# Transformer layers with stick-breaking, latent and memory attention over 1024 tokens

A Trainium2 kernel in raw Bass, and a series of changes to it. Each change is traced through the code, then its result is given.

The residual stays in SBUF as `R`, and SP streams weight chunks into the two slots of `WST`. ScalarE rounds each chunk into `WH`, GpSimd writes the remainder to `WL`, and TensorE multiplies by both. Each attention head has eight query tiles: `scores` fills the PSUM bank pair t % 2, `prob` and `probs` turn it into weights in `SC[:, t % 4]`, `transpose_p` moves them through banks 4 and 5, `hi_tile` copies them to `HH`, `lo_half` writes the remainder to `HL`, and `values` accumulates in banks 6 and 7. `heads_of` emits the heads in order on every engine, the middle ones in a loop. Counting semaphores such as `s_done`, `e_done`, `p_done`, `th_done` and `tl_done` carry all ordering between engines.

## The inputs

The reference program's inputs, by name, type and shape:

~~~text
x: float32 [1, 1024, 1024]
c: float32 [1, 1024]
a_mod_w: float32 [1, 1024, 3072]
a_mod_b: float32 [1, 3072]
a_norm_g: float32 [1, 1024]
a_w_in: float32 [1, 1024, 4096]
a_conv_w: float32 [1, 3, 1024]
a_w_out: float32 [1, 1024, 1024]
kv_mod_w: float32 [1024, 2048]
kv_mod_b: float32 [2048]
kv_norm_g: float32 [1024]
w_kv: float32 [1024, 2048]
b_mod_w: float32 [1, 1024, 3072]
b_mod_b: float32 [1, 3072]
b_norm_g: float32 [1, 1024]
b_w_qz: float32 [1, 1024, 2048]
b_w_out: float32 [1, 1024, 1024]
final_norm_g: float32 [1024]
mem_2: float32 [1, 256, 1024]
positions_2: int32 [1, 1024]
norm_g_l0_2: float32 [1024]
w_in_l0_2: float32 [1024, 1952]
q_norm_g_l0_2: float32 [384]
kv_norm_g_l0_2: float32 [256]
w_uq_l0_2: float32 [384, 1152]
w_ukv_l0_2: float32 [256, 1536]
mem_norm_g_l0_2: float32 [1024]
w_mem_kv_l0_2: float32 [1024, 512]
w_out_l0_2: float32 [1024, 1024]
norm_g_l1_2: float32 [1024]
w_in_l1_2: float32 [1024, 2048]
w_fnet_l1_2: float32 [4, 192, 192]
mem_norm_g_l1_2: float32 [1024]
w_mem_kv_l1_2: float32 [1024, 512]
w_out_l1_2: float32 [1024, 1024]
final_norm_g_2: float32 [1024]
~~~

## The kernel

This version passes the check below. Parts that the changes do not touch are left out, as marked.

~~~python
import math
from contextlib import ExitStack
import numpy as np
import concourse.bass as bass
import concourse.mybir as mybir
F32 = mybir.dt.float32
F32R = mybir.dt.float32r
I32 = mybir.dt.int32
ALU = mybir.AluOpType
ACT = mybir.ActivationFunctionType
AX = mybir.AxisListType
P = 128
D = 1024
KT = D // P
TOK = 1024
HALF = 512
EPS = 1e-6
HEAD = 64
SB_HEADS = 16
MLA_HEADS = 12
ROPE = 32
RH = ROPE // 2
MEM_HEADS = 4
N_MEM = 256
Q_LORA_T = 3
KV_LORA_T = 2
GATE0 = 8
L0_COLS = [0, 128, 256, 384, 512, 640, 672, 800] + [928 + P * j for j in range(8)]
STAGES = [("a_in", 32), ("a_out", 8), ("kv", 16), ("qz", 16), ("b_out", 8), ("l0", 16),
          ("uq", 9), ("ukv", 12), ("mem", 4), ("l0_out", 8)]
FIRST = {}
# ... lines 32 to 35 left out
CHUNKS = _n
COUNT = dict(STAGES)
KTILES = {"uq": Q_LORA_T, "ukv": KV_LORA_T}
VECTORS = [("c", 8), ("a_b", 24), ("kv_b", 16), ("b_b", 24), ("a_g", 8), ("kv_g", 8), ("b_g", 8),
           ("f1_g", 8), ("l0_g", 8), ("q_g", 3), ("ckv_g", 2), ("mem_g", 8), ("f2_g", 8),
           ("conv", 24), ("freq", 1)]
COL = {}
_n = 0
for _name, _count in VECTORS:
    COL[_name] = _n
    _n += _count
NVEC = _n
TWO_PI = 2.0 * math.pi
C1 = 6.28125
C2 = float(np.float32(np.round((TWO_PI - C1) * 2.0 ** 23) / 2.0 ** 23))
C3 = TWO_PI - C1 - C2
MAGIC = 1.5 * 2.0 ** 23
PI_F = float(np.nextafter(np.float32(math.pi), np.float32(0)))
SLOT_W = TOK + 4
LOOP = True
def repeat(eng, first, end, body):
    if LOOP and end - first > 1:
        with eng.Fori(first, end) as i:
            body(i)
    else:
        for i in range(first, end):
            body(i)
def build(nc, wall, vecs, xT, mod_a, mod_rest, pos, memT, out):
    ctx = ExitStack()
    def sb(name, shape, dt=F32):
        return ctx.enter_context(nc.sbuf_tensor(name, shape, dt))
    def sem(name):
        return ctx.enter_context(nc.semaphore(name))
    def dram(name, shape):
        return nc.dram_tensor(name, shape, F32, kind="Internal").ap()
# ... lines 71 to 82 left out
    with ctx:
        R = sb("R", [P, KT * TOK])
        HH = sb("HH", [P, KT * TOK], F32R)
        HL = sb("HL", [P, KT * TOK], F32R)
        WST = sb("WST", [P, 2, D])
        WH = sb("WH", [P, 2, D], F32R)
        WL = sb("WL", [P, 2, D], F32R)
        ACC = sb("ACC", [P, 6, TOK])
        XS = sb("XS", [P, 3, TOK])
        SC = sb("SC", [P, 4, SLOT_W])
        QH = sb("QH", [P, 2, TOK], F32R)
        QL = sb("QL", [P, 2, TOK], F32R)
        VV = sb("VV", [P, TOK], F32R)
        VS = sb("VS", [P, 2, TOK], F32R)
        IDF = sb("IDF", [P, P])
        IDR = sb("IDR", [P, P], F32R)
        ONE = sb("ONE", [P, P])
        LATER = sb("LATER", [P, P])
        VEC = sb("VEC", [P, NVEC])
        CS = sb("CS", [P, KT])
        MOD = sb("MOD", [P, 64])
        GS = sb("GS", [P, 24])
        SM = sb("SM", [P, 4, 8])
        COLS = sb("COLS", [P, 8, 4])
        PS = ctx.enter_context(nc.psum_tensor("PS", [P, 8, HALF], F32))
# ... lines 108 to 130 left out
        tab_seq = sem("tab_seq")
        tab_stored = sem("tab_stored")
        sin_done = sem("sin_done")
        rope_seq = sem("rope_seq")
        cs_loaded = sem("cs_loaded")
        mem_loaded = sem("mem_loaded")
        qk_hi = sem("qk_hi")
        qk_lo = sem("qk_lo")
        s_done = sem("s_done")
        m_done = sem("m_done")
        nb_done = sem("nb_done")
        e_done = sem("e_done")
        rc_done = sem("rc_done")
        p_done = sem("p_done")
        scan_done = sem("scan_done")
        tr_done = sem("tr_done")
        th_done = sem("th_done")
        tl_done = sem("tl_done")
        av_done = sem("av_done")
        ob_done = sem("ob_done")
        oo_done = sem("oo_done")
        out_ready = sem("out_ready")
        x_loaded = [sem(f"x_loaded{i}") for i in range(8)]
        w_loaded = [sem(f"w_loaded{i}") for i in range(2)]
        xs_loaded = [sem(f"xs_loaded{i}") for i in range(3)]
# ... lines 156 to 160 left out
        def rk(k):
            return R[:, bass.ds(k * TOK, TOK)]
        def hk(h, k, n=TOK):
            return h[:, k * TOK:k * TOK + n]
        def two(ap):
            return ap.rearrange("p (a b) -> p a b", a=2)
        def chunk_psum(par, ntok=TOK):
            return PS[:, 2 * par:2 * par + 2, :] if ntok == TOK else PS[:, 2 * par, 0:ntok]
        def like(ap, ntok=TOK):
            return two(ap) if ntok == TOK else ap
        def vcol(name, k=0, n=1):
            return VEC[:, COL[name] + k:COL[name] + k + n]
        def work(s, n=TOK):
            return SC[:, s, 0:n]
        def xs(s, n=TOK, rows=P):
            return XS[0:rows, s, 0:n]
        def tiles(t):
            return t.rearrange("(m p) n -> m p n", p=P)
        def mem_tile(k):
            return ACC[:, 4 + k // 4, (k % 4) * N_MEM:(k % 4 + 1) * N_MEM]
        def wall_at(g):
            return wall[bass.ds(g, 1)].rearrange("a p n -> (a p) n")
        XSN = {}
        at = [0, 0, 0]
        def plan(stage, slots, dmas=None):
            for n, s in enumerate(slots):
                at[s] += 16 * (dmas[n] if dmas else 1)
                XSN[stage, n] = (s, at[s])
# ... lines 189 to 200 left out
        def xs_count(stage, n0, per, i):
            s, c = XSN[stage, n0]
            if (stage, n0 + per) not in XSN:
                return s, c
            return s, c + (XSN[stage, n0 + per][1] - c) * i
# ... lines 206 to 225 left out
        ES_END = tuple(es)
        G0 = {"b_out": 0, "l0_out": 64}
        TABLE_STEPS = 18
        ROPE_STEPS = 6
        class Pass:
            def __init__(self, name, heads, rows, causal, scale, nk):
                self.name, self.heads, self.rows, self.causal = name, heads, rows, causal
                self.scale, self.nk, self.stacked = scale, nk, rows == HEAD
                self.nkt = [(t + 1 if causal else nk // P) for t in range(8)]
                self.halves = [(n + 3) // 4 for n in self.nkt]
                self.vsteps = (nk // P + 3) // 4
                self.before = [sum(self.halves[:t]) for t in range(8)]
                self.per = sum(self.halves)
        sbk = Pass("sb", SB_HEADS, HEAD, True, 1.0 / math.sqrt(HEAD), TOK)
        mla = Pass("mla", MLA_HEADS, HEAD + ROPE, False, 1.0 / math.sqrt(HEAD + ROPE), TOK)
        mmx = Pass("memory", MEM_HEADS, HEAD, False, 1.0 / math.sqrt(HEAD), N_MEM)
        heads = th = tl = soft = 0
        for a in (sbk, mla, mmx):
            a.head0, a.th0, a.tl0, a.soft0 = heads, th, tl, soft
            heads += a.heads
            th += a.heads * a.per
            tl += a.heads * (a.per + a.vsteps)
            soft += 0 if a.causal else 8 * a.heads
        def th_count(a, h, t, half):
            return a.th0 + h * a.per + a.before[t] + half + 1
        def tl_count(a, h, t, half, last=False):
            n = a.tl0 + h * (a.per + a.vsteps) + a.vsteps + a.before[t] + half + 1
            return n + (a.vsteps if t == 7 and not last else 0)
        def v_count(a, h, step, first=False):
            if first:
                return a.tl0 + step + 1
            return a.tl0 + (h - 1) * (a.per + a.vsteps) + a.vsteps + a.before[7] + step + 1
        def heads_of(eng, a, body):
            body(0, 0, True, False)
            body(1, 1, False, False)
            def pair(i):
                for j in range(2):
                    body(2 * i + j, j, False, False)
            repeat(eng, 1, a.heads // 2 - 1, pair)
            body(a.heads - 2, 0, False, False)
            body(a.heads - 1, 1, False, True)
        def keys_by_queries(H, a, t, half):
            lo, hi = 4 * half, min(a.nkt[t], 4 * half + 4)
            hf, q = t // 4, (t % 4) * P
            v = H[:, 4096 * hf:4096 * hf + 4096].rearrange("p (k q) -> p k q", q=HALF)
            return v[:, lo:hi, q:q + P], hi - lo
        def v_parity(a, step, j, first=False):
            if first:
                return (a.tl0 + step) % 2
            odd = (a.per + a.vsteps) % 2
            return (a.tl0 + odd * (1 - j) + a.vsteps + a.before[7] + step) % 2
        def parity(a, t, half, j=0, last=False):
            odd = (a.per + a.vsteps) % 2
            extra = a.vsteps if t == 7 and not last else 0
            return (a.tl0 + odd * j + a.vsteps + a.before[t] + half + extra) % 2
        block = ctx.enter_context(nc.Block())
        @block.sync
        def _(sp):
            def xs_load(slot, dst, src):
                sp.dma_start(dst, src).then_inc(xs_loaded[slot], 16)
            def load_chunk(g, par):
                sp.wait_ge(w_lo, g - 1)
                sp.dma_start(WST[:, par, :], wall_at(g)).then_inc(w_loaded[par], 16)
            def stream(first, end):
                if (end - first) % 2:
                    load_chunk(first, first % 2)
                    first += 1
                def pair(i):
                    for j in range(2):
                        load_chunk(first + 2 * i + j, (first + j) % 2)
                repeat(sp, 0, (end - first) // 2, pair)
# ... lines 297 to 310 left out
                def mod_tile(i):
                    slot, _ = XSN["mod_rest", i]
                    if first and i < 3:
                        sp.wait_ge(tab_stored, 32)
                    else:
                        sp.wait_ge(mod_acc, 16 + 6 * c + i - 2)
                    xs_load(slot, xs(slot),
                            mod_rest[bass.ds(6 * c + i, 1)].rearrange("a p n -> (a p) n"))
# ... lines 319 to 339 left out
            def rows(t, r, n):
                return t[bass.ds(r, n), :]
            def load_head(a, h):
                g = 3 * (a.head0 + h)
                sp.wait_ge(qk_lo, g - 2 if not (isinstance(h, int) and h == 0) else g)
                if a is mla:
                    xs_load(0, XS[0:HEAD, 0, :], rows(q2_d, HEAD * h, HEAD))
# ... lines 347 to 368 left out
            def store_out(a, h, hf, row0, dst):
                sp.wait_ge(oo_done, 2 * (a.head0 + h) + hf + 1)
                sp.dma_start(dst[bass.ds(row0 + HEAD * h, HEAD), hf * HALF:(hf + 1) * HALF],
                             ACC[0:HEAD, 2 + hf, 0:HALF]).then_inc(o_stored[hf], 16)
            def attend(a, dst, row0):
                load_head(a, 0)
                def head(h, j, first, last):
                    if not last:
                        load_head(a, h + 1)
                    if not first:
                        store_out(a, h - 1, 1, row0, dst)
                    store_out(a, h, 0, row0, dst)
                heads_of(sp, a, head)
                store_out(a, a.heads - 1, 1, row0, dst)
            def load_product(stage, name, product, gate0, gate_d, stored):
                for s in range(2):
                    sp.wait_ge(o_stored[s], 16 * stored)
                for k in range(8):
                    if k >= 2:
                        sp.wait_ge(t_ready, T0[name] + k - 1)
                    sp.dma_start(work(k % 2), gate_d[gate0 + k]).then_inc(gate_loaded[k % 2], 16)
                    if k >= 3:
                        sp.wait_ge(h_ready, H0[name] + k - 2)
                    xs_load(k % 3, xs(k % 3), product[k * P:(k + 1) * P, :])
# ... lines 393 to 440 left out
        def _(pool):
# ... lines 442 to 449 left out
            def lo_chunk(g, par):
                pool.wait_ge(w_hi, g + 1)
                gp.tensor_tensor(WL[:, par, :], WST[:, par, :], WH[:, par, :].bitcast(F32),
                                 ALU.subtract).then_inc(w_lo, 1)
            def lo_chunks(first, end):
                if (end - first) % 2:
                    lo_chunk(first, first % 2)
                    first += 1
                def pair(i):
                    for j in range(2):
                        lo_chunk(first + 2 * i + j, (first + j) % 2)
                repeat(pool, 0, (end - first) // 2, pair)
# ... lines 462 to 485 left out
            def lo_heads(a):
                lo_head(a, 0, 0)
                heads_of(pool, a, lambda h, j, first, last:
                         None if last else lo_head(a, h + 1, 1 - j))
# ... lines 490 to 498 left out
        def _(act):
            sc = nc.scalar
            def stage(name, bodies, round_next=True):
                g0, n = FIRST[name], COUNT[name]
                def step(body, m, j, half, last):
                    g, par = g0 + m, (g0 + j) % 2
                    if round_next or not last:
                        act.wait_ge(w_loaded[1 - par], 16 * (half + par + 1))
                        act.wait_ge(chunk_done, g)
                        sc.activation(WH[:, 1 - par, :], WST[:, 1 - par, :], ACT.Copy)\
                            .then_inc(w_hi, 1)
                    body(m, j, g, par)
                begin = 0
                for end, body in bodies:
                    def pair(i, last=False):
                        for j in range(2):
                            step(body, 2 * i + j, j, (g0 + j) // 2 + i, last and j == 1)
                    pairs = end // 2
                    tail = end == n and n % 2 == 0
                    if begin == 0:
                        pair(0)
                        begin = 1
                    repeat(act, begin, pairs - tail, pair)
                    if tail:
                        pair(pairs - 1, True)
                    begin = pairs
                if n % 2:
                    step(body, n - 1, 0, (g0 + n - 1) // 2, True)
            def first_chunk(g):
                act.wait_ge(w_loaded[g % 2], 16 * (g // 2 + 1))
                sc.activation(WH[:, g % 2, :], WST[:, g % 2, :], ACT.Copy).then_inc(w_hi, 1)
            def store_chunk(name, dst, func=ACT.Copy, ntok=TOK):
                def body(m, j, g, par):
                    act.wait_ge(chunk_done, g + 1)
                    act.wait_ge(es_stored[j], ES0[name][j] + 8 * (m - j))
                    sc.activation(like(work(j, ntok), ntok), chunk_psum(par, ntok), func)\
                        .then_inc(psum_freed, 1)
                    act.wait_ge(psum_freed, g + 1)
                    act.dma_start(dst[bass.ds(m, 1)].rearrange("a p n -> (a p) n"),
                                  work(j, ntok)).then_inc(es_stored[j], 16)
                return body
            def squares(name, k, src, ntok=TOK):
                act.wait_ge(acc_done, SQ[name][2] + k)
                sc.activation(work(k % 2, ntok), src, ACT.Square).then_inc(sq_done, 1)
            def rstd(name):
                act.wait_ge(stat_dve, 2 * STAT[name] + 2)
                sc.activation(SM[:, 2, :], SM[:, 1, :], ACT.Sqrt).then_inc(stat_act, 1)
            def hi_tiles(name, kts, src, shift=None, ntok=TOK, xs_stage=None, t_wait=True):
                for k in range(kts):
                    if t_wait:
# ... lines 549 to 554 left out
                    if shift is None:
                        sc.activation(hk(HH, k, ntok), src(k), ACT.Copy).then_inc(hi_ready, 1)
                    else:
                        sc.activation(hk(HH, k, ntok), src(k), ACT.Identity, bias=shift(k))\
                            .then_inc(hi_ready, 1)
            act.wait_ge(vec_loaded, 16)
            sc.activation(CS[:], vcol("c", 0, 8), ACT.Silu).then_inc(silu_c, 1)
            for k in range(8):
                act.wait_ge(x_loaded[k], 16)
# ... lines 564 to 573 left out
            def a_in(c):
                for i in range(4):
                    g, par = 4 * c + i, i % 2
                    act.wait_ge(w_loaded[1 - par], 16 * (2 * c + (i + 1) // 2 + 1))
                    act.wait_ge(chunk_done, g)
                    sc.activation(WH[:, 1 - par, :], WST[:, 1 - par, :], ACT.Copy).then_inc(w_hi, 1)
                    if i == 0:
                        act.wait_ge(chunk_done, g + 1)
# ... lines 582 to 589 left out
            repeat(act, 1, 8, a_in)
            hi_tiles("a_out", 8, lambda k: xs(k % 3), xs_stage="y", t_wait=False)
            def out_squares(stat):
                def body(m, j, g, par):
                    act.wait_ge(psum_freed, g + 1)
                    act.wait_ge(acc_done, SQ[stat][2] + m)
                    sc.activation(work(j), rk(m), ACT.Square).then_inc(sq_done, 1)
                return body
            stage("a_out", [(8, out_squares("kv"))])
# ... lines 599 to 602 left out
            stage("qz", [(8, store_chunk("qz", tiles(qz_d))),
                         (16, store_chunk("qz", tiles(qz_d), ACT.Silu))], round_next=False)
            def hi_head(a, h, j, which):
                n = 3 * h + which
                s, c = xs_count(a.name, which, 3, h)
                act.wait_ge(xs_loaded[s], c)
                if which == 2:
                    if not (isinstance(h, int) and h == 0):
                        act.wait_ge(tr_done, v_count(a, h - 1, a.vsteps - 1,
                                                     isinstance(h, int) and h == 1))
                    sc.activation(VV[:, 0:a.nk], xs(2, a.nk), ACT.Copy).then_inc(qk_hi, 1)
                    return
                if not (isinstance(h, int) and h < 2):
                    act.wait_ge(s_done, 8 * (a.head0 + h - 1))
                r = P if a.stacked else a.rows
                if which == 0:
                    sc.activation(QH[0:r, j, :], xs(0, TOK, r), ACT.Copy).then_inc(qk_hi, 1)
                else:
                    sc.activation(WH[0:r, j, 0:a.nk], xs(1, a.nk, r), ACT.Copy).then_inc(qk_hi, 1)
            def scores_in(t, n):
                if n <= HALF:
                    return PS[:, 2 * (t % 2), 0:n]
                return PS[:, 2 * (t % 2):2 * (t % 2) + 2, :].rearrange("p a b -> p (a b)")[:, 0:n]
            def prob(a, h, t):
                u = 8 * (a.head0 + h) + t
                n = a.nkt[t] * P
                if a.causal:
                    act.wait_ge(s_done, u + 1)
                    sc.activation(SC[:, t % 4, 0:n], scores_in(t, n), ACT.Sigmoid, scale=-a.scale)\
                        .then_inc(e_done, 1)
                else:
                    act.wait_ge(nb_done, a.soft0 + 8 * h + t + 1)
                    sc.activation(SC[:, t % 4, 0:n], scores_in(t, n), ACT.Exp, scale=a.scale,
                                  bias=COLS[:, t, 1:2], accum_out=COLS[:, t, 2:3])\
                        .then_inc(e_done, 1)
            def hi_tile(a, h, j, t, last):
                for half in range(a.halves[t]):
                    dst, n = keys_by_queries(HH, a, t, half)
                    act.wait_ge(tr_done, tl_count(a, h, t, half, last))
                    src = PS[:, 4 + parity(a, t, half, j, last), 0:n * P].rearrange("p (k q) -> p k q", q=P)
                    sc.activation(dst, src, ACT.Copy).then_inc(th_done, 1)
            def lower(a, h, hf):
                act.wait_ge(av_done, 2 * (a.head0 + h) + hf + 1)
                act.wait_ge(oo_done, 2 * (a.head0 + h))
                sc.activation(ACC[0:HEAD, hf, 0:HALF], PS[HEAD:P, 6 + hf, :], ACT.Copy)\
                    .then_inc(ob_done, 1)
            def attend(a):
                for w in range(3):
                    hi_head(a, 0, 0, w)
                ahead = 2 if a.causal else 1
                for t in range(ahead):
                    prob(a, 0, t)
                def head(h, j, first, last):
                    for t in range(8):
                        if t + ahead < 8:
                            prob(a, h, t + ahead)
                        elif not last:
                            prob(a, h + 1, t + ahead - 8)
                        if t == 0 and not first:
                            lower(a, h - 1, 0)
                        hi_tile(a, h, j, t, last)
                        if t == 4 and not first:
                            lower(a, h - 1, 1)
                        if t in (1, 2, 3) and not last:
                            hi_head(a, h + 1, 1 - j, t - 1)
                heads_of(act, a, head)
                for hf in range(2):
                    lower(a, a.heads - 1, hf)
            attend(sbk)
            act.wait_ge(chunk_done, FIRST["b_out"])
            first_chunk(FIRST["b_out"])
            hi_tiles("b_out", 8, lambda k: xs(k % 3))
            stage("b_out", [(8, out_squares("x3"))])
            rstd("x3")
            for k in range(8):
                act.wait_ge(t_ready, T0["x3"] + k + 1)
                squares("l0", k, rk(k))
# ... lines 680 to 717 left out
        def _(dve):
            v = nc.vector
            def sum_clear(name):
                v.memset(work(2), 0.0).then_inc(acc_done, 1)
            def sum_add(name, m, j, ntok=TOK):
                q0, _, a0 = SQ[name]
                dve.wait_ge(sq_done, q0 + m + 1)
                dve.wait_ge(acc_done, a0 + m + 1)
                v.tensor_tensor(work(2, ntok), work(2, ntok), work(j, ntok), ALU.add)\
                    .then_inc(acc_done, 1)
            def stats(name, size, ntok=TOK):
                n, s = ntok // P, STAT[name]
                dve.wait_ge(stat_mm, 2 * s + 1)
                v.tensor_scalar(SM[:, 0, 0:n], PS[:, 4, 0:n], 1.0 / size, EPS, ALU.mult, ALU.add)\
                    .then_inc(stat_dve, 1)
                dve.wait_ge(stat_dve, 2 * s + 1)
                v.reciprocal(SM[:, 1, 0:n], SM[:, 0, 0:n]).then_inc(stat_dve, 1)
                dve.wait_ge(stat_mm, 2 * s + 2)
            def rstd_rows(ntok=TOK):
                return PS[:, 5:7, :] if ntok == TOK else PS[:, 5, 0:ntok]
            def normed(name, kts, src, tmp, gain, shift=None, ntok=TOK):
                def scaled(k):
                    if H0[name] + k >= 3:
                        dve.wait_ge(h_ready, H0[name] + max(0, k - 2))
                    v.scalar_tensor_tensor(out=like(tmp(k), ntok), in0=like(src(k), ntok),
                                           scalar=gain(k), in1=rstd_rows(ntok), op0=ALU.mult,
                                           op1=ALU.mult).then_inc(t_ready, 1)
                for k in range(min(2, kts)):
                    scaled(k)
# ... lines 747 to 757 left out
            def mod_add(n, grp, kt, slot, count, first):
                dve.wait_ge(xs_loaded[slot], count)
                if first:
                    dve.wait_ge(acc_clear, 1 if isinstance(n, int) and n < 16 else 2)
                else:
                    dve.wait_ge(mod_acc, n - (1 if isinstance(n, int) and n < 16 else 5))
                v.scalar_tensor_tensor(out=ACC[:, grp, :], in0=xs(slot), scalar=kt,
                                       in1=ACC[:, grp, :], op0=ALU.mult, op1=ALU.add)\
                    .then_inc(mod_acc, 1)
# ... lines 767 to 816 left out
            v.memset(SC[:, 1, 0:2], 0.0).then_inc(acc_clear, 1)
            dve.wait_ge(acc_clear, 3)
            def a_in(c, first):
                def mods(i0):
                    for i in range(i0, i0 + 3):
                        slot, _ = XSN["mod_rest", i]
                        count = XSN["mod_rest", i][1] + 32 * c
                        mod_add(16 + 6 * c + i, i, CS[:, bass.ds(c, 1)], slot, count, first)
# ... lines 825 to 831 left out
                tap = lambda i: VEC[:, bass.ds(COL["conv"] + 8 * i + c, 1)]
                v.tensor_scalar(t, cu[:, 2:2 + TOK], tap(2), None, ALU.mult).then_inc(conv_seq, 1)
                for i in (1, 0):
                    dve.wait_ge(conv_seq, 3 * c + 2 - i)
                    v.scalar_tensor_tensor(out=t, in0=cu[:, i:i + TOK], scalar=tap(i), in1=t,
                                           op0=ALU.mult, op1=ALU.add).then_inc(conv_seq, 1)
                mods(0)
                dve.wait_ge(chunk_done, 4 * c + 3)
                dve.wait_ge(conv_seq, 3 * c + 3)
                v.tensor_tensor(two(t), chunk_psum(0), two(t), ALU.mult).then_inc(psum_freed, 1)
                mods(3)
                dve.wait_ge(psum_freed, 4 * c + 4)
                v.tensor_tensor(t, t, work(3), ALU.mult).then_inc(y_ready, 1)
            a_in(0, True)
            repeat(dve, 1, 8, lambda c: a_in(c, False))
# ... lines 847 to 854 left out
            def lo_tiles(name, stage):
                for k in range(8):
                    dve.wait_ge(hi_ready, H0[name] + k + 1)
                    v.tensor_tensor(hk(HL, k), xs(k % 3), hk(HH, k).bitcast(F32), ALU.subtract)\
                        .then_inc(h_ready, 1)
            def out_chunks(name, stat, gate):
                g0, n = FIRST[name], COUNT[name]
                def pair(i):
                    for j in range(2):
                        m, par = 2 * i + j, (g0 + j) % 2
                        dve.wait_ge(chunk_done, g0 + m + 1)
                        v.scalar_tensor_tensor(out=two(rk(m)), in0=chunk_psum(par),
                                               scalar=gate(m), in1=two(rk(m)), op0=ALU.mult,
                                               op1=ALU.add).then_inc(psum_freed, 1)
                        sum_add(stat, m, j)
                repeat(dve, 0, n // 2, pair)
# ... lines 871 to 877 left out
            normed("qz", 8, rk, lambda k: xs(k % 3), lambda k: GS[:, 16 + k:17 + k],
                   lambda k: MOD[:, 40 + k:41 + k])
            def row_max(a, h, t):
                u = 8 * (a.head0 + h) + t
                s = a.soft0 + 8 * h + t
                dve.wait_ge(s_done, u + 1)
                src = PS[:, 2 * (t % 2):2 * (t % 2) + 2, :] if a.nk > HALF else \
                    PS[:, 2 * (t % 2), 0:a.nk]
                v.reduce_max(COLS[:, t, 0:1], src, AX.XY if a.nk > HALF else AX.X)\
                    .then_inc(m_done, 1)
                dve.wait_ge(m_done, s + 1)
                v.tensor_scalar(COLS[:, t, 1:2], COLS[:, t, 0:1], -a.scale, None, ALU.mult)\
                    .then_inc(nb_done, 1)
            def probs(a, h, t):
                u = 8 * (a.head0 + h) + t
                n = a.nkt[t] * P
                if a.causal:
                    dve.wait_ge(e_done, u + 1)
                    v.memset(SC[:, t % 4, n:n + 1], 1.0).then_inc(scan_done, 1)
                    s = SC[:, t % 4, 0:n]
                    v.tensor_tensor_scan(s[:, ::-1], s[:, ::-1], ACC[:, 5, TOK - n:][:, ::-1], 1.0,
                                         ALU.mult, ALU.max).then_inc(scan_done, 1)
                    dve.wait_ge(scan_done, 2 * u + 2)
                    v.tensor_tensor(s, SC[:, t % 4, 1:n + 1], s, ALU.subtract).then_inc(p_done, 1)
                else:
                    dve.wait_ge(e_done, u + 1)
                    v.reciprocal(COLS[:, t, 3:4], COLS[:, t, 2:3]).then_inc(rc_done, 1)
                    dve.wait_ge(rc_done, a.soft0 + 8 * h + t + 1)
                    v.tensor_scalar(SC[:, t % 4, 0:n], SC[:, t % 4, 0:n], COLS[:, t, 3:4], None,
                                    ALU.mult).then_inc(p_done, 1)
            def lo_half(a, h, j, t, half, last):
                hi, n = keys_by_queries(HH, a, t, half)
                lo, _ = keys_by_queries(HL, a, t, half)
                dve.wait_ge(th_done, th_count(a, h, t, half))
                src = PS[:, 4 + parity(a, t, half, j, last), 0:n * P].rearrange("p (k q) -> p k q", q=P)
                v.tensor_tensor(lo, src, hi.bitcast(F32), ALU.subtract).then_inc(tl_done, 1)
            def v_tiles(a, h, j, first=False):
                for step in range(a.vsteps):
                    n = min(HALF, a.nk - HALF * step)
                    c = v_count(a, h, step, first)
                    dve.wait_ge(tr_done, c)
                    v.tensor_copy(VS[:, j, HALF * step:HALF * step + n],
                                  PS[:, 4 + v_parity(a, step, j, first), 0:n].bitcast(F32R))\
                        .then_inc(tl_done, 1)
            def output(a, h, hf):
                g = a.head0 + h
                dve.wait_ge(ob_done, 2 * g + hf + 1)
                dve.wait_ge(o_stored[hf], 16 * g)
                v.tensor_tensor(ACC[0:HEAD, 2 + hf, 0:HALF], PS[0:HEAD, 6 + hf, :],
                                ACC[0:HEAD, hf, 0:HALF], ALU.add).then_inc(oo_done, 1)
            def attend(a):
                v_tiles(a, 0, 0, True)
                if a.causal:
                    probs(a, 0, 0)
                else:
                    row_max(a, 0, 0)
                    row_max(a, 0, 1)
                    probs(a, 0, 0)
                def head(h, j, first, last):
                    for t in range(8):
                        nxt = (h, t + 1) if t < 7 else (h + 1, 0)
                        nxt2 = (h, t + 2) if t < 6 else (h + 1, t - 6)
                        if t < 7 or not last:
                            probs(a, *nxt)
                        if t == 7 and not last:
                            v_tiles(a, h + 1, 1 - j)
                        if t == 0 and not first:
                            output(a, h - 1, 0)
                        lo_half(a, h, j, t, 0, last)
                        if not a.causal and (t < 6 or not last):
                            row_max(a, *nxt2)
                        if a.halves[t] == 2:
                            lo_half(a, h, j, t, 1, last)
                        if t == 4 and not first:
                            output(a, h - 1, 1)
                heads_of(dve, a, head)
                for hf in range(2):
                    output(a, a.heads - 1, hf)
            v.memset(ACC[:, 5, 0:TOK - P], 0.0).then_inc(acc_clear, 1)
            v.tensor_copy(ACC[:, 5, TOK - P:], LATER[:]).then_inc(acc_clear, 1)
            dve.wait_ge(acc_clear, 5)
            attend(sbk)
            def products(name, stage):
                def product(k):
                    s, c = XSN[stage, k]
                    dve.wait_ge(xs_loaded[s], c)
                    dve.wait_ge(gate_loaded[k % 2], G0[name] + 16 * (k // 2 + 1))
                    v.tensor_tensor(xs(k % 3), xs(k % 3), work(k % 2), ALU.mult)\
                        .then_inc(t_ready, 1)
                product(0)
                for k in range(8):
                    if k + 1 < 8:
                        product(k + 1)
                    dve.wait_ge(hi_ready, H0[name] + k + 1)
                    v.tensor_tensor(hk(HL, k), xs(k % 3), hk(HH, k).bitcast(F32), ALU.subtract)\
                        .then_inc(h_ready, 1)
# ... lines 974 to 993 left out
            for b in range(3):
# ... lines 995 to 1001 left out
                if b:
                    for s in range(2):
                        dve.wait_ge(rope_stored[s], 16 * b)
                v.tensor_tensor(o1, t1, cos, ALU.mult).then_inc(rope_seq, 1)
                v.tensor_tensor(m, t2, sin, ALU.mult).then_inc(rope_seq, 1)
                dve.wait_ge(rope_seq, r0 + 2)
                v.tensor_tensor(o1, o1, m, ALU.subtract).then_inc(rope_seq, 1)
                v.tensor_tensor(o2, t2, cos, ALU.mult).then_inc(rope_seq, 1)
                dve.wait_ge(rope_seq, r0 + 4)
                v.tensor_tensor(m, t1, sin, ALU.mult).then_inc(rope_seq, 1)
                dve.wait_ge(rope_seq, r0 + 5)
                v.tensor_tensor(o2, o2, m, ALU.add).then_inc(rope_seq, 1)
            dve.wait_ge(rope_stored[0], 48)
            sum_clear("ukv")
# ... lines 1016 to 1037 left out
        def _(pe):
            t_ = nc.tensor
            def mod_columns(groups, done):
                for grp in range(groups):
                    for f in range(8):
                        last = t_.matmul(PS[:, 7, 8 * grp + f:8 * grp + f + 1],
                                         ACC[:, grp, f * P:(f + 1) * P], ONE[:, 0:1],
                                         start=True, stop=True)
                last.then_inc(mod_mm, 1)
# ... lines 1047 to 1077 left out
            def project(name, ntok=TOK):
                g0, n = FIRST[name], COUNT[name]
                for m in range(2):
                    chunk(name, g0 + m, (g0 + m) % 2, m == 0, ntok)
                def pair(i):
                    for j in range(2):
                        chunk(name, g0 + 2 * i + j, (g0 + j) % 2, False, ntok)
                repeat(pe, 1, n // 2, pair)
                if n % 2:
                    chunk(name, g0 + n - 1, (g0 + n - 1) % 2, False, ntok)
            def scores(a, h, j, t, start=False):
                g = a.head0 + h
                u = 8 * g + t
                if t == 0:
                    pe.wait_ge(qk_lo, 3 * g + 2)
                if not (isinstance(u, int) and u < 2):
                    pe.wait_ge(e_done, u - 1)
                n = a.nkt[t] * P
                q = slice(t * P, (t + 1) * P)
                terms = ((QH, WH), (QH, WL)) if a.stacked else ((QH, WH), (QL, WH), (QH, WL))
                r = P if a.stacked else a.rows
                for b in range((n + HALF - 1) // HALF):
                    w = min(HALF, n - b * HALF)
                    for i, (x, y) in enumerate(terms):
                        last = t_.matmul(PS[:, 2 * (t % 2) + b, 0:w], x[0:r, j, q],
                                         y[0:r, j, b * HALF:b * HALF + w],
                                         start=(i == 0), stop=(i == len(terms) - 1))
                last.then_inc(s_done, 1)
            def bank_free(c):
                if not (isinstance(c, int) and c <= 2):
                    pe.wait_ge(tl_done, c - 2)
            def transpose_v(a, h, j, first=False):
                g = a.head0 + h
                pe.wait_ge(qk_lo, 3 * g + 3)
                for step in range(a.vsteps):
                    bank_free(v_count(a, h, step, first))
                    for k in range(4 * step, min(4 * step + 4, a.nk // P)):
                        last = t_.transpose(
                            PS[:, 4 + v_parity(a, step, j, first),
                               (k % 4) * P:(k % 4 + 1) * P].bitcast(F32R),
                            VV[:, k * P:(k + 1) * P], IDR[:])
                    last.then_inc(tr_done, 1)
            def transpose_p(a, h, j, t, half, last_head):
                g = a.head0 + h
                if half == 0:
                    pe.wait_ge(p_done, 8 * g + t + 1)
                bank_free(tl_count(a, h, t, half, last_head))
                for k in range(4 * half, min(4 * half + 4, a.nkt[t])):
                    last = t_.transpose(PS[:, 4 + parity(a, t, half, j, last_head),
                                           (k % 4) * P:(k % 4 + 1) * P],
                                        SC[:, t % 4, k * P:(k + 1) * P], IDF[:])
                last.then_inc(tr_done, 1)
            def values(a, h, j, hf, part, last_head=False):
                g = a.head0 + h
                n = a.nkt[4 * hf + 3]
                each = (n + 3) // 4
                if part == 0:
                    t, half = 4 * hf + 3, a.halves[4 * hf + 3] - 1
                    pe.wait_ge(tl_done, tl_count(a, h, t, half, last_head))
                    if not (isinstance(h, int) and g == 0):
                        pe.wait_ge(oo_done, 2 * g + hf - 1)
                for k in range(each * part, min(n, each * part + each)):
                    c0 = max(0, k * P - hf * HALF) if a.causal else 0
                    for i, H in enumerate((HH, HL)):
                        base = 4096 * hf + HALF * k
                        last = t_.matmul(PS[:, 6 + hf, c0:HALF], VS[:, j, k * P:(k + 1) * P],
                                         H[:, base + c0:base + HALF], start=(k == 0 and i == 0),
                                         stop=(k == n - 1 and i == 1))
                    if k == n - 1:
                        last.then_inc(av_done, 1)
            def attend(a):
                transpose_v(a, 0, 0, True)
                scores(a, 0, 0, 0)
                scores(a, 0, 0, 1)
                def head(h, j, first, last):
                    for t in range(8):
                        if t == 7 and not last:
                            transpose_v(a, h + 1, 1 - j)
                        transpose_p(a, h, j, t, 0, last)
                        if t < 6:
                            scores(a, h, j, t + 2)
                        elif not last:
                            scores(a, h + 1, 1 - j, t - 6)
                        if a.halves[t] == 2:
                            transpose_p(a, h, j, t, 1, last)
                        if t >= 4:
                            values(a, h, j, 0, t - 4, last)
                        elif not first:
                            values(a, h - 1, 1 - j, 1, t)
                heads_of(pe, a, head)
                for part in range(4):
                    values(a, a.heads - 1, (a.heads - 1) % 2, 1, part, True)
            pe.wait_ge(consts, 4)
            pe.wait_ge(mod_acc, 16)
            mod_columns(2, 1)
# ... lines 1173 to 1198 left out
def kernel(**inputs):
# ... lines 1200 to 1202 left out
    def chunks(w, cols):
        kt = w.shape[0] // P
        t = np.stack([w[:, c:c + P] for c in cols]).reshape(len(cols), kt, P, P)
        t = t.transpose(0, 2, 1, 3).reshape(len(cols), P, kt * P)
        full = np.zeros((len(cols), P, D), w.dtype)
        full[:, :, :kt * P] = t
        return full
# ... lines 1210 to 1219 left out
    def columns(vec):
        return vec.reshape(-1, P).T
    freq = (1.0 / (np.float32(10000.0) ** (np.arange(0, ROPE, 2, dtype=np.float32) / np.float32(ROPE))))
    vecs = np.concatenate([
# ... lines 1224 to 1228 left out
        np.tile(freq.astype(np.float32), P // RH)[:, None]], axis=1)
# ... lines 1230 to 1241 left out
    args = [nc.dram_tensor(k, v.shape, mybir.dt.from_np(v.dtype), kind="ExternalInput").ap()
            for k, v in arrays.items()]
    out = nc.dram_tensor("out", (KT, P, TOK), F32, kind="ExternalOutput").ap()
# ... lines 1245 to 1249 left out
~~~

## The check

Each version is built for the chip and then run in the instruction-level simulator with its race detector on. The run must end, and the outputs must be finite and agree with the reference within bounds. A version can fail by a data race (a PSUM bank conflict among them), a semaphore race, a deadlock, NaN or inf, wrong values, a read of memory that it has not written, or a refusal by the build. The simulator fills memory that was never written with NaN and refuses most reads of bytes that still belong to an earlier tile.

## Change 1, to the kernel above

~~~diff
--- before.py
+++ after.py
@@ -53,6 +53,7 @@
 PI_F = float(np.nextafter(np.float32(math.pi), np.float32(0)))
 SLOT_W = TOK + 4
 LOOP = True
+ORDER = {True: (False, '0p1', (1, 2, 3), 3, 2), False: (True, 'p01', (1, 2, 3), 2, 1)}
 def repeat(eng, first, end, body):
     if LOOP and end - first > 1:
         with eng.Fori(first, end) as i:
@@ -236,6 +237,9 @@
                 self.vsteps = (nk // P + 3) // 4
                 self.before = [sum(self.halves[:t]) for t in range(8)]
                 self.per = sum(self.halves)
+                self.s_ahead = ORDER[causal][3]
+                self.p_ahead = ORDER[causal][4]
+                self.order = ORDER[causal]
         sbk = Pass("sb", SB_HEADS, HEAD, True, 1.0 / math.sqrt(HEAD), TOK)
         mla = Pass("mla", MLA_HEADS, HEAD + ROPE, False, 1.0 / math.sqrt(HEAD + ROPE), TOK)
         mmx = Pass("memory", MEM_HEADS, HEAD, False, 1.0 / math.sqrt(HEAD), N_MEM)
@@ -635,12 +639,12 @@
                     sc.activation(SC[:, t % 4, 0:n], scores_in(t, n), ACT.Exp, scale=a.scale,
                                   bias=COLS[:, t, 1:2], accum_out=COLS[:, t, 2:3])\
                         .then_inc(e_done, 1)
-            def hi_tile(a, h, j, t, last):
-                for half in range(a.halves[t]):
-                    dst, n = keys_by_queries(HH, a, t, half)
-                    act.wait_ge(tr_done, tl_count(a, h, t, half, last))
-                    src = PS[:, 4 + parity(a, t, half, j, last), 0:n * P].rearrange("p (k q) -> p k q", q=P)
-                    sc.activation(dst, src, ACT.Copy).then_inc(th_done, 1)
+            def hi_tile(a, h, j, t, half, last):
+                dst, n = keys_by_queries(HH, a, t, half)
+                act.wait_ge(tr_done, tl_count(a, h, t, half, last))
+                src = PS[:, 4 + parity(a, t, half, j, last), 0:n * P]
+                sc.activation(dst, src.rearrange("p (k q) -> p k q", q=P), ACT.Copy)\
+                    .then_inc(th_done, 1)
             def lower(a, h, hf):
                 act.wait_ge(av_done, 2 * (a.head0 + h) + hf + 1)
                 act.wait_ge(oo_done, 2 * (a.head0 + h))
@@ -649,22 +653,27 @@
             def attend(a):
                 for w in range(3):
                     hi_head(a, 0, 0, w)
-                ahead = 2 if a.causal else 1
-                for t in range(ahead):
+                for t in range(a.s_ahead):
                     prob(a, 0, t)
                 def head(h, j, first, last):
                     for t in range(8):
-                        if t + ahead < 8:
-                            prob(a, h, t + ahead)
-                        elif not last:
-                            prob(a, h + 1, t + ahead - 8)
                         if t == 0 and not first:
                             lower(a, h - 1, 0)
-                        hi_tile(a, h, j, t, last)
+                        nxt = (h, t + a.s_ahead) if t + a.s_ahead < 8 else \
+                            (h + 1, t + a.s_ahead - 8)
+                        for step in a.order[1]:
+                            if step == "p" and (t + a.s_ahead < 8 or not last):
+                                prob(a, *nxt)
+                            if step == "0":
+                                hi_tile(a, h, j, t, 0, last)
+                            if step == "1" and a.halves[t] == 2:
+                                hi_tile(a, h, j, t, 1, last)
                         if t == 4 and not first:
                             lower(a, h - 1, 1)
-                        if t in (1, 2, 3) and not last:
-                            hi_head(a, h + 1, 1 - j, t - 1)
+                        if t in a.order[2] and not last:
+                            for w in range(3):
+                                if a.order[2][w] == t:
+                                    hi_head(a, h + 1, 1 - j, w)
                 heads_of(act, a, head)
                 for hf in range(2):
                     lower(a, a.heads - 1, hf)
@@ -927,25 +936,26 @@
                                 ACC[0:HEAD, hf, 0:HALF], ALU.add).then_inc(oo_done, 1)
             def attend(a):
                 v_tiles(a, 0, 0, True)
-                if a.causal:
-                    probs(a, 0, 0)
-                else:
-                    row_max(a, 0, 0)
-                    row_max(a, 0, 1)
-                    probs(a, 0, 0)
+                if not a.causal:
+                    for t in range(a.s_ahead):
+                        row_max(a, 0, t)
+                for t in range(a.p_ahead):
+                    probs(a, 0, t)
                 def head(h, j, first, last):
+                    def ahead(t, n):
+                        return (h, t + n) if t + n < 8 else (h + 1, t + n - 8)
                     for t in range(8):
-                        nxt = (h, t + 1) if t < 7 else (h + 1, 0)
-                        nxt2 = (h, t + 2) if t < 6 else (h + 1, t - 6)
-                        if t < 7 or not last:
-                            probs(a, *nxt)
                         if t == 7 and not last:
                             v_tiles(a, h + 1, 1 - j)
                         if t == 0 and not first:
                             output(a, h - 1, 0)
+                        if a.order[0] and (t + a.p_ahead < 8 or not last):
+                            probs(a, *ahead(t, a.p_ahead))
                         lo_half(a, h, j, t, 0, last)
-                        if not a.causal and (t < 6 or not last):
-                            row_max(a, *nxt2)
+                        if not a.order[0] and (t + a.p_ahead < 8 or not last):
+                            probs(a, *ahead(t, a.p_ahead))
+                        if not a.causal and (t + a.s_ahead < 8 or not last):
+                            row_max(a, *ahead(t, a.s_ahead))
                         if a.halves[t] == 2:
                             lo_half(a, h, j, t, 1, last)
                         if t == 4 and not first:
@@ -1147,17 +1157,17 @@
                         last.then_inc(av_done, 1)
             def attend(a):
                 transpose_v(a, 0, 0, True)
-                scores(a, 0, 0, 0)
-                scores(a, 0, 0, 1)
+                for t in range(a.s_ahead):
+                    scores(a, 0, 0, t)
                 def head(h, j, first, last):
                     for t in range(8):
                         if t == 7 and not last:
                             transpose_v(a, h + 1, 1 - j)
                         transpose_p(a, h, j, t, 0, last)
-                        if t < 6:
-                            scores(a, h, j, t + 2)
+                        if t + a.s_ahead < 8:
+                            scores(a, h, j, t + a.s_ahead)
                         elif not last:
-                            scores(a, h + 1, 1 - j, t - 6)
+                            scores(a, h + 1, 1 - j, t + a.s_ahead - 8)
                         if a.halves[t] == 2:
                             transpose_p(a, h, j, t, 1, last)
                         if t >= 4:
~~~

The change adds an ORDER table that sets, per pass kind, how far scores, prob, probs and row_max run ahead, and reorders the ScalarE and VectorE steps within each tile. Two things are to be checked: whether each causal prob overwrites SC[:, t % 4] only after transpose_p has read it, and whether the nb_done count each non-causal prob awaits can be reached before that tile's later hi_tile calls.

In the causal pass `s_ahead` is 3, so `prob` of tile t+3 writes the slot of tile t-1. It first waits for `s_done` at u + 1. TensorE gives that increment in `scores(a, h, j, t + a.s_ahead)`, issued after both halves of `transpose_p` for tile t-1. The Trainium skill's page "TensorE: Matmul & The Clock Gate" states that matmuls, of which a transpose is one, complete in program order. The slot has been read.

In the `mla` pass `soft0` is 0, `th0` is 16 * 12 = 192 and `s_ahead` is 2. VectorE's prologue runs `row_max` for tiles 0 and 1, leaving `nb_done` at 2. On ScalarE, order `'p01'` puts `prob` of tile 2 first at t = 0, and it waits for `nb_done` at 3.

The third increment comes from `row_max(a, *ahead(t, a.s_ahead))`, which stands after `lo_half(a, h, j, t, 0, last)`. That `lo_half` waits for `th_done` at 193. `hi_tile` of tile 0 supplies it, and it is queued on ScalarE behind the waiting `prob`. Neither engine can advance.

Verdict: it deadlocks.

Result: the version deadlocked.

~~~text
DeadlockException: Deadlock detected!
simulate(): machine quiescent with 58 timeline(s) still parked — deadlock:
  core 0 I-1061: parked on SemWait { wait: SyncWait { sync_type: semaphore, id: 129, ant_name: Some("qk_hi"), wait_mode: sem_ge_imm, wait_value: Some(52), wait_reg: None }, receive_overhead_ns: 35 }
  core 0 I-1063: parked on DeviceAcquire { device: Engine { engine: Pool, component: WAIT_STAGE }, role: OTHER, parts: DeviceParts { mask: 65535, mode: 0 } }
  core 0 I-2673: parked on DeviceAcquire { device: Engine { engine: Activation, component: WAIT_STAGE }, role: OTHER, parts: DeviceParts { mask: 65535, mode: 0 } }
  core 0 I-2673: parked on SemWait { wait: SyncWait { sync_type: semaphore, id: 133, ant_name: Some("nb_done"), wait_mode: sem_ge_imm, wait_value: Some(3), wait_reg: None }, receive_overhead_ns: 8 }
[cut]
~~~

## Change 2, to the kernel above

~~~diff
--- before.py
+++ after.py
@@ -236,6 +236,9 @@
                 self.vsteps = (nk // P + 3) // 4
                 self.before = [sum(self.halves[:t]) for t in range(8)]
                 self.per = sum(self.halves)
+                self.s_ahead = 3
+                self.e_ahead = 3 if causal else 2
+                self.p_ahead = 2 if causal else 1
         sbk = Pass("sb", SB_HEADS, HEAD, True, 1.0 / math.sqrt(HEAD), TOK)
         mla = Pass("mla", MLA_HEADS, HEAD + ROPE, False, 1.0 / math.sqrt(HEAD + ROPE), TOK)
         mmx = Pass("memory", MEM_HEADS, HEAD, False, 1.0 / math.sqrt(HEAD), N_MEM)
@@ -635,12 +638,12 @@
                     sc.activation(SC[:, t % 4, 0:n], scores_in(t, n), ACT.Exp, scale=a.scale,
                                   bias=COLS[:, t, 1:2], accum_out=COLS[:, t, 2:3])\
                         .then_inc(e_done, 1)
-            def hi_tile(a, h, j, t, last):
-                for half in range(a.halves[t]):
-                    dst, n = keys_by_queries(HH, a, t, half)
-                    act.wait_ge(tr_done, tl_count(a, h, t, half, last))
-                    src = PS[:, 4 + parity(a, t, half, j, last), 0:n * P].rearrange("p (k q) -> p k q", q=P)
-                    sc.activation(dst, src, ACT.Copy).then_inc(th_done, 1)
+            def hi_tile(a, h, j, t, half, last):
+                dst, n = keys_by_queries(HH, a, t, half)
+                act.wait_ge(tr_done, tl_count(a, h, t, half, last))
+                src = PS[:, 4 + parity(a, t, half, j, last), 0:n * P]
+                sc.activation(dst, src.rearrange("p (k q) -> p k q", q=P), ACT.Copy)\
+                    .then_inc(th_done, 1)
             def lower(a, h, hf):
                 act.wait_ge(av_done, 2 * (a.head0 + h) + hf + 1)
                 act.wait_ge(oo_done, 2 * (a.head0 + h))
@@ -654,17 +657,19 @@
                     prob(a, 0, t)
                 def head(h, j, first, last):
                     for t in range(8):
-                        if t + ahead < 8:
-                            prob(a, h, t + ahead)
-                        elif not last:
-                            prob(a, h + 1, t + ahead - 8)
                         if t == 0 and not first:
                             lower(a, h - 1, 0)
-                        hi_tile(a, h, j, t, last)
+                        nxt = (h, t + a.e_ahead) if t + a.e_ahead < 8 else \
+                            (h + 1, t + a.e_ahead - 8)
+                        hi_tile(a, h, j, t, 0, last)
+                        if t + a.e_ahead < 8 or not last:
+                            prob(a, *nxt)
+                        if a.halves[t] == 2:
+                            hi_tile(a, h, j, t, 1, last)
                         if t == 4 and not first:
                             lower(a, h - 1, 1)
-                        if t in (1, 2, 3) and not last:
-                            hi_head(a, h + 1, 1 - j, t - 1)
+                        if t in (2, 3, 4) and not last:
+                            hi_head(a, h + 1, 1 - j, t - 2)
                 heads_of(act, a, head)
                 for hf in range(2):
                     lower(a, a.heads - 1, hf)
@@ -927,25 +932,26 @@
                                 ACC[0:HEAD, hf, 0:HALF], ALU.add).then_inc(oo_done, 1)
             def attend(a):
                 v_tiles(a, 0, 0, True)
-                if a.causal:
-                    probs(a, 0, 0)
-                else:
-                    row_max(a, 0, 0)
-                    row_max(a, 0, 1)
-                    probs(a, 0, 0)
+                if not a.causal:
+                    for t in range(a.s_ahead):
+                        row_max(a, 0, t)
+                for t in range(a.p_ahead):
+                    probs(a, 0, t)
                 def head(h, j, first, last):
+                    def ahead(t, n):
+                        return (h, t + n) if t + n < 8 else (h + 1, t + n - 8)
                     for t in range(8):
-                        nxt = (h, t + 1) if t < 7 else (h + 1, 0)
-                        nxt2 = (h, t + 2) if t < 6 else (h + 1, t - 6)
-                        if t < 7 or not last:
-                            probs(a, *nxt)
                         if t == 7 and not last:
                             v_tiles(a, h + 1, 1 - j)
                         if t == 0 and not first:
                             output(a, h - 1, 0)
+                        if a.causal and (t + a.p_ahead < 8 or not last):
+                            probs(a, *ahead(t, a.p_ahead))
                         lo_half(a, h, j, t, 0, last)
-                        if not a.causal and (t < 6 or not last):
-                            row_max(a, *nxt2)
+                        if not a.causal and (t + a.p_ahead < 8 or not last):
+                            probs(a, *ahead(t, a.p_ahead))
+                        if not a.causal and (t + a.s_ahead < 8 or not last):
+                            row_max(a, *ahead(t, a.s_ahead))
                         if a.halves[t] == 2:
                             lo_half(a, h, j, t, 1, last)
                         if t == 4 and not first:
@@ -1147,17 +1153,17 @@
                         last.then_inc(av_done, 1)
             def attend(a):
                 transpose_v(a, 0, 0, True)
-                scores(a, 0, 0, 0)
-                scores(a, 0, 0, 1)
+                for t in range(a.s_ahead):
+                    scores(a, 0, 0, t)
                 def head(h, j, first, last):
                     for t in range(8):
                         if t == 7 and not last:
                             transpose_v(a, h + 1, 1 - j)
                         transpose_p(a, h, j, t, 0, last)
-                        if t < 6:
-                            scores(a, h, j, t + 2)
+                        if t + a.s_ahead < 8:
+                            scores(a, h, j, t + a.s_ahead)
                         elif not last:
-                            scores(a, h + 1, 1 - j, t - 6)
+                            scores(a, h + 1, 1 - j, t + a.s_ahead - 8)
                         if a.halves[t] == 2:
                             transpose_p(a, h, j, t, 1, last)
                         if t >= 4:
~~~

The change runs scores three tiles ahead, sets separate distances for prob and probs, splits hi_tile by half, and moves hi_head one tile later. Two things are to be checked: whether attend's ScalarE prologue and head together issue prob exactly once per tile in the order e_done counts, and whether each score bank pair in PS has been read before scores refills it.

Each `prob` fills `SC[:, t % 4, 0:n]` and adds one to `e_done`. The ScalarE prologue still runs `for t in range(ahead)` with `ahead = 2 if a.causal else 1`, which gives tiles 0 and 1. `head` begins at t + `a.e_ahead`, which is tile 3 at t = 0. Tile 2 of head 0 is issued by neither, and tile 3's increment brings `e_done` to 3, the count `probs` awaits for tile 2.

`probs` then scans 384 columns of `SC[:, 2]` that hold no sigmoid. They hold the sums of squares that `sum_add` left in `work(2)`. Such sums are not confined below 1, so the running product leaves fp32's range, and the subtraction of neighbouring infinities gives NaN.

`scores` waits for `e_done` at u - 1. The missing increment only makes that wait stricter, so each bank pair that `prob` reads has been read before its refill. A second fault follows from the gap: sixteen heads issue 127 `prob` calls, while the last causal tile awaits 128. Tile 2 of head 0 comes first.

Verdict: it produces NaN or inf.

Result: the version produced NaN or inf.

~~~text
NonfiniteError: SC has 48006 nonfinite elements, 97.66845703125%
~~~

## Change 3, to the kernel above

~~~diff
--- before.py
+++ after.py
@@ -236,6 +236,9 @@
                 self.vsteps = (nk // P + 3) // 4
                 self.before = [sum(self.halves[:t]) for t in range(8)]
                 self.per = sum(self.halves)
+                self.s_ahead = 3
+                self.e_ahead = 3 if causal else 2
+                self.p_ahead = 2 if causal else 1
         sbk = Pass("sb", SB_HEADS, HEAD, True, 1.0 / math.sqrt(HEAD), TOK)
         mla = Pass("mla", MLA_HEADS, HEAD + ROPE, False, 1.0 / math.sqrt(HEAD + ROPE), TOK)
         mmx = Pass("memory", MEM_HEADS, HEAD, False, 1.0 / math.sqrt(HEAD), N_MEM)
@@ -635,12 +638,12 @@
                     sc.activation(SC[:, t % 4, 0:n], scores_in(t, n), ACT.Exp, scale=a.scale,
                                   bias=COLS[:, t, 1:2], accum_out=COLS[:, t, 2:3])\
                         .then_inc(e_done, 1)
-            def hi_tile(a, h, j, t, last):
-                for half in range(a.halves[t]):
-                    dst, n = keys_by_queries(HH, a, t, half)
-                    act.wait_ge(tr_done, tl_count(a, h, t, half, last))
-                    src = PS[:, 4 + parity(a, t, half, j, last), 0:n * P].rearrange("p (k q) -> p k q", q=P)
-                    sc.activation(dst, src, ACT.Copy).then_inc(th_done, 1)
+            def hi_tile(a, h, j, t, half, last):
+                dst, n = keys_by_queries(HH, a, t, half)
+                act.wait_ge(tr_done, tl_count(a, h, t, half, last))
+                src = PS[:, 4 + parity(a, t, half, j, last), 0:n * P]
+                sc.activation(dst, src.rearrange("p (k q) -> p k q", q=P), ACT.Copy)\
+                    .then_inc(th_done, 1)
             def lower(a, h, hf):
                 act.wait_ge(av_done, 2 * (a.head0 + h) + hf + 1)
                 act.wait_ge(oo_done, 2 * (a.head0 + h))
@@ -649,22 +652,23 @@
             def attend(a):
                 for w in range(3):
                     hi_head(a, 0, 0, w)
-                ahead = 2 if a.causal else 1
-                for t in range(ahead):
+                for t in range(a.e_ahead):
                     prob(a, 0, t)
                 def head(h, j, first, last):
                     for t in range(8):
-                        if t + ahead < 8:
-                            prob(a, h, t + ahead)
-                        elif not last:
-                            prob(a, h + 1, t + ahead - 8)
                         if t == 0 and not first:
                             lower(a, h - 1, 0)
-                        hi_tile(a, h, j, t, last)
+                        nxt = (h, t + a.e_ahead) if t + a.e_ahead < 8 else \
+                            (h + 1, t + a.e_ahead - 8)
+                        hi_tile(a, h, j, t, 0, last)
+                        if t + a.e_ahead < 8 or not last:
+                            prob(a, *nxt)
+                        if a.halves[t] == 2:
+                            hi_tile(a, h, j, t, 1, last)
                         if t == 4 and not first:
                             lower(a, h - 1, 1)
-                        if t in (1, 2, 3) and not last:
-                            hi_head(a, h + 1, 1 - j, t - 1)
+                        if t in (2, 3, 4) and not last:
+                            hi_head(a, h + 1, 1 - j, t - 2)
                 heads_of(act, a, head)
                 for hf in range(2):
                     lower(a, a.heads - 1, hf)
@@ -927,25 +931,26 @@
                                 ACC[0:HEAD, hf, 0:HALF], ALU.add).then_inc(oo_done, 1)
             def attend(a):
                 v_tiles(a, 0, 0, True)
-                if a.causal:
-                    probs(a, 0, 0)
-                else:
-                    row_max(a, 0, 0)
-                    row_max(a, 0, 1)
-                    probs(a, 0, 0)
+                if not a.causal:
+                    for t in range(a.s_ahead):
+                        row_max(a, 0, t)
+                for t in range(a.p_ahead):
+                    probs(a, 0, t)
                 def head(h, j, first, last):
+                    def ahead(t, n):
+                        return (h, t + n) if t + n < 8 else (h + 1, t + n - 8)
                     for t in range(8):
-                        nxt = (h, t + 1) if t < 7 else (h + 1, 0)
-                        nxt2 = (h, t + 2) if t < 6 else (h + 1, t - 6)
-                        if t < 7 or not last:
-                            probs(a, *nxt)
                         if t == 7 and not last:
                             v_tiles(a, h + 1, 1 - j)
                         if t == 0 and not first:
                             output(a, h - 1, 0)
+                        if a.causal and (t + a.p_ahead < 8 or not last):
+                            probs(a, *ahead(t, a.p_ahead))
                         lo_half(a, h, j, t, 0, last)
-                        if not a.causal and (t < 6 or not last):
-                            row_max(a, *nxt2)
+                        if not a.causal and (t + a.p_ahead < 8 or not last):
+                            probs(a, *ahead(t, a.p_ahead))
+                        if not a.causal and (t + a.s_ahead < 8 or not last):
+                            row_max(a, *ahead(t, a.s_ahead))
                         if a.halves[t] == 2:
                             lo_half(a, h, j, t, 1, last)
                         if t == 4 and not first:
~~~

The change gives ScalarE and VectorE new run-ahead distances for prob, probs and row_max, splits hi_tile by half and moves hi_head one tile later, leaving TensorE's attend as it was. Two things are to be checked: whether causal prob can wait on s_done without holding back a hi_tile that scores depends on, and whether every row_max in VectorE's prologue can get its s_done count before probs runs.

For each tile of the causal pass ScalarE now issues `hi_tile` half 0, `prob` of tile t+3, then `hi_tile` half 1 where the tile has one. The Trainium skill's page "PSUM — Partial Sum Buffer" calls this queue strict FIFO. TensorE still issues `scores` two tiles ahead. At t = 6 of head 0, `prob` of head 1, tile 1 waits for `s_done` at 10. TensorE issues those scores at t = 7, after `transpose_v(a, h + 1, 1 - j)`.

The second step of that `transpose_v` has `v_count` 14, so `bank_free` awaits `tl_done` at 12. Count 12 is `lo_half` of tile 6, half 1 (2 + 8 + 1 + 1). It awaits `th_done` at 10, which `hi_tile` of the same half gives, and that copy is queued behind the waiting `prob`. The ring of three engines is closed.

In `mla`, VectorE's prologue runs `row_max` for tiles 0 to 2, and the third awaits `s_done` at 131. TensorE's prologue reaches 130. Its next scores follow `transpose_p` of tile 0, which awaits `p_done` at 129 from the `probs` behind that `row_max`. This second ring lies after the causal pass, which stops first.

Verdict: it deadlocks.

Result: the version deadlocked.

~~~text
DeadlockException: Deadlock detected!
simulate(): machine quiescent with 27 timeline(s) still parked — deadlock:
  core 0 I-1707: parked on SemWait { wait: SyncWait { sync_type: semaphore, id: 131, ant_name: Some("s_done"), wait_mode: sem_ge_imm, wait_value: Some(10), wait_reg: None }, receive_overhead_ns: 8 }
  core 0 I-1709: parked on DeviceAcquire { device: Engine { engine: Activation, component: WAIT_STAGE }, role: OTHER, parts: DeviceParts { mask: 65535, mode: 0 } }
  core 0 I-1711: parked on DeviceAcquire { device: Engine { engine: Activation, component: WAIT_STAGE }, role: OTHER, parts: DeviceParts { mask: 65535, mode: 0 } }
  core 0 I-1713: parked on DeviceAcquire { device: Engine { engine: Activation, component: WAIT_STAGE }, role: OTHER, parts: DeviceParts { mask: 65535, mode: 0 } }
[cut]
~~~

## Change 4, to the kernel above

~~~diff
--- before.py
+++ after.py
@@ -140,6 +140,7 @@
         m_done = sem("m_done")
         nb_done = sem("nb_done")
         e_done = sem("e_done")
+        mask_done = sem("mask_done")
         rc_done = sem("rc_done")
         p_done = sem("p_done")
         scan_done = sem("scan_done")
@@ -257,13 +258,15 @@
             return a.tl0 + (h - 1) * (a.per + a.vsteps) + a.vsteps + a.before[7] + step + 1
         def heads_of(eng, a, body):
             body(0, 0, True, False)
-            body(1, 1, False, False)
-            def pair(i):
-                for j in range(2):
-                    body(2 * i + j, j, False, False)
-            repeat(eng, 1, a.heads // 2 - 1, pair)
-            body(a.heads - 2, 0, False, False)
-            body(a.heads - 1, 1, False, True)
+            if a.heads % 2 == 0 and a.heads > 4:
+                def pair(i):
+                    body(2 * i + 1, 1, False, False)
+                    body(2 * i + 2, 0, False, False)
+                repeat(eng, 0, a.heads // 2 - 1, pair)
+            else:
+                for h in range(1, a.heads - 1):
+                    body(h, h % 2, False, False)
+            body(a.heads - 1, (a.heads - 1) % 2, False, True)
         def keys_by_queries(H, a, t, half):
             lo, hi = 4 * half, min(a.nkt[t], 4 * half + 4)
             hf, q = t // 4, (t % 4) * P
@@ -515,9 +518,6 @@
                             step(body, 2 * i + j, j, (g0 + j) // 2 + i, last and j == 1)
                     pairs = end // 2
                     tail = end == n and n % 2 == 0
-                    if begin == 0:
-                        pair(0)
-                        begin = 1
                     repeat(act, begin, pairs - tail, pair)
                     if tail:
                         pair(pairs - 1, True)
~~~

The change declares a semaphore mask_done, rewrites heads_of so its loop starts at head 1, and drops the separately emitted first pair in ScalarE's stage. Two things are to be checked: whether waits and slot parities in the head bodies are right when head 1 arrives as a loop value, and whether stage issues every chunk once with correct w_loaded and es_stored thresholds from i = 0.

For 16 heads the loop runs i = 0 to 6 and emits heads 1 to 14; for 12 it emits 1 to 10. Four heads take the plain `for`. Each head comes once, in order, with j equal to h % 2, as `parity` and the `QH` and `VS` slots require. Head 1 as a loop value asks `hi_head` for head 2, beyond the exceptions `h == 0`, `h == 1` and `h < 2`. Its own `scores` have u of at least 8, and its `bank_free` counts exceed 2. `values` for head 0 now meets `pe.wait_ge(oo_done, 2 * g + hf - 1)` with g = 0 and hf = 1, a wait for 0, which is already true.

In `stage`, `repeat(act, begin, pairs - tail, pair)` starts at 0. "qz" runs pairs 0 to 3, then 4 to 6, then 7 as tail: 16 chunks once each. `half` equals g // 2, so 16 * (half + par + 1) counts the loads through chunk g + 1 in its slot. `8 * (m - j)` is 16 * i, the i earlier stores from slot j, and zero for the first pair. `mask_done` is declared and guards nothing.

Verdict: it passes the check.

Result: the version passed the check.
